# A change to a kernel

A Trainium2 kernel in Tile for eight cores. Each change is traced through the code before it is run; then its result is given, and at the end why.

## The inputs

From the reference program:

~~~python
D_MODEL = 2048
BATCH = 1
SEQ = 512
DEPTH = 1
GRID_W = 64
ROPE_THETA = 10000.0
Q_BLOCK = 128
EPS = 1e-6
HEAD_DIM = 128
HA = 8
HKV = 2
G_A = HA // HKV
HB = 8
QK_NOPE = 128
QK_ROPE = 64
V_DIM = 128
KV_RANK = 512
QK_B = QK_NOPE + QK_ROPE
W_QA = HA * HEAD_DIM
W_KA = HKV * HEAD_DIM
W_VA = HKV * HEAD_DIM
W_QB = HB * QK_B
W_CKV = KV_RANK
W_KPE = QK_ROPE
W_IN = W_QA + W_KA + W_VA + W_QB + W_CKV + W_KPE
MIX_A = HA * HEAD_DIM
MIX_B = HB * V_DIM
MIX_W = MIX_A + MIX_B
D_FF = 4 * D_MODEL
N_MOD = 6
kernel_name = "hybrid_gqa_mla_axialrope_block"
_drawn_inputs = setup_float32
def setup_float32(seed: int = 0) -> dict:
    key = jax.random.key(0)
    ks = jax.random.split(key, 20)
    f = jnp.float32
    def w(k, shape, fan_in):
        return jax.random.normal(k, shape, f) * (fan_in ** -0.5)
    def gain(k, shape):
        return 1.0 + 0.05 * jax.random.normal(k, shape, f)
    L = DEPTH
    return {
        "x": jax.random.normal(ks[0], (BATCH, SEQ, D_MODEL), f),
        "c": jax.random.normal(ks[1], (BATCH, D_MODEL), f),
        "w_ada": w(ks[2], (L, D_MODEL, N_MOD * D_MODEL), D_MODEL),
        "b_ada": 0.02 * jax.random.normal(ks[3], (L, N_MOD * D_MODEL), f),
        "g_pre_attn": gain(ks[4], (L, D_MODEL)),
        "w_in": w(ks[5], (L, D_MODEL, W_IN), D_MODEL),
        "g_q_a": gain(ks[6], (L, HEAD_DIM)),
        "g_k_a": gain(ks[7], (L, HEAD_DIM)),
        "g_ckv": gain(ks[8], (L, KV_RANK)),
        "w_kv_b": w(ks[9], (L, KV_RANK, HB * (QK_NOPE + V_DIM)), KV_RANK),
        "g_out_a": gain(ks[10], (L, MIX_A)),
        "g_out_b": gain(ks[11], (L, MIX_B)),
        "w_out": w(ks[12], (L, MIX_W, D_MODEL), MIX_W),
        "g_post_attn": gain(ks[13], (L, D_MODEL)),
        "g_pre_mlp": gain(ks[14], (L, D_MODEL)),
        "w_mlp_in": w(ks[15], (L, D_MODEL, D_FF), D_MODEL),
        "w_mlp_out": w(ks[16], (L, D_FF, D_MODEL), D_FF),
        "g_post_mlp": gain(ks[17], (L, D_MODEL)),
    }
def setup_float32(seed=0):
    import zlib
    import numpy as np
    out = dict(_drawn_inputs(seed))
    spreads = {}
    factors = {'g_pre_attn': 7.518,
     'g_q_a': 8.0,
     'g_k_a': 8.0,
     'g_ckv': 3.505,
     'g_out_a': 3.224,
     'g_out_b': 3.352}
    for name, (base, spread) in spreads.items():
        noise = np.random.default_rng([zlib.crc32(name.encode()), seed]).standard_normal(out[name].shape)
        drawn = base * np.exp(spread * noise) if base else spread * noise
        out[name] = __import__('jax').numpy.asarray(drawn.astype(out[name].dtype))
    for name, factor in factors.items():
        out[name] = (out[name] * factor).astype(out[name].dtype)
    return out
def setup_inputs():
    return {k: jnp.asarray(v).astype(jnp.bfloat16) for k, v in setup_float32(0).items()}
~~~

## The kernel

This version passes the check below. Parts that the changes do not touch are left out, as marked.

~~~python
import numpy as np
import ml_dtypes
import concourse.bass as bass
from concourse import mybir
BF = mybir.dt.bfloat16
F32 = mybir.dt.float32
ALU = mybir.AluOpType
ACT = mybir.ActivationFunctionType
AX = mybir.AxisListType
RG = [list(range(8))]
ALL = ("core_a", "core_b", "hbm")
EPS = 1e-6
def input_shard_spec():
    return {
        "w_kv_b": (None, None, ALL),
        "w_mlp_in": (None, None, ALL),
        "w_mlp_out": (None, ALL, None),
    }
def _rope_np(dim):
    t = np.arange(512)
    row, col = (t // 64).astype(np.float32), (t % 64).astype(np.float32)
    half = dim // 2
    inv = np.float32(10000.0) ** (-np.arange(0, half, 2, dtype=np.float32) / np.float32(half))
    ar, ac = row[:, None] * inv, col[:, None] * inv
    ang = np.concatenate([ar, ar, ac, ac], axis=-1).astype(np.float32)
    def lay(a):
        return a.reshape(4, 128, dim).transpose(1, 0, 2).reshape(128, 4 * dim)
    return lay(np.cos(ang)).astype(np.float32), lay(np.sin(ang)).astype(np.float32)
def kernel(tc, ins, outs):
    nc = tc.nc
    V, S, G, T = nc.vector, nc.scalar, nc.gpsimd, nc.tensor
    out = outs[0]
    def gate(later, *earlier, sync=True):
        kind = mybir.DependencyClass.Sync if sync else mybir.DependencyClass.NoSync
        for e in earlier:
            tc.add_manual_dep(later.ins, e.ins.name, mybir.DependencyInfo(kind, mybir.DependencyReason.DATA), reason="pace")
    p = np.arange(128)
    ident = np.eye(128, dtype=np.float32)
    selY = np.zeros((128, 2, 32), np.float32)
    for t in range(2):
        for i in range(16):
            selY[np.arange(8) * 16 + i, t, t * 16 + i] = 1
    selX = np.zeros((8, 128, 2, 32), np.float32)
    for k in range(8):
# ... lines 45 to 53 left out
    d_cb = nc.inline_tensor(cb, name="c_bf")
    d_cf = nc.inline_tensor(cf, name="c_f32")
    d_tab = nc.inline_tensor(ctab, name="c_tab")
    d_sx = nc.inline_tensor(selX.reshape(1024, 64).astype(ml_dtypes.bfloat16), name="c_selx")
    pid = nc.sync.partition_id()
# ... lines 59 to 61 left out
    with es:
# ... lines 63 to 65 left out
        K = 1024
        def ov(shape, dt, name, kb):
            return ovp.tile(shape, dt, name=name, tag=name, offset=int(kb * K))
        def st(shape, dt=BF, name=None, tag=None, bufs=1):
            return sb.tile(shape, dt, name=name, tag=tag or name, bufs=bufs)
        def ps(name, shape, dt=F32, tag="acc"):
            return psp.tile(shape, dt, name=name, tag=tag, bufs={"acc": 4, "tp": 2, "sm": 2}[tag])
        def xchg(pairs, stream, **kw):
            with tc.collective(replica_groups=RG, shared_outs=[o[:] for o, _ in pairs], sems=len(pairs), stream=stream) as cc:
                incs = [cc.remote_dma_broadcast_einops(o[:], i, remote_sem=s, **kw) for (o, i), s in zip(pairs, cc.sems)]
                trig = list(cc.triggers)
                for (o, _), s, n in zip(pairs, cc.sems, incs):
                    cc.wait_inc(s, n, acquire=[o[:]])
            return trig
        nc.scalar.preload_act_table_set("natural_log_exp_and_others")
        ET = mybir.EngineType
        es.enter_context(tc.manual_schedule(engines={ET.PE, ET.Activation, ET.DVE, ET.Pool}))
        DS = nc.sync.dma_start
        ct = st([128, 16], BF, "ct")
        DS(out=ct[:], in_=ins["c"][0, :].rearrange("(p j) -> p j", j=16))
        consb = st([128, 192], BF, "consb")
        DS(out=consb[:, 0:128], in_=d_cb[:, 0:128])
        x = ov([128, 4, 2048], BF, "x", 0)
        xin = ins["x"][0].rearrange("(t p) d -> p t d", p=128)
        DS(out=x[:, 0, :], in_=xin[:, 0, :])
        consf = st([128, 129], F32, "consf")
        wa = ins["w_ada"][0].rearrange("(p j) n -> p j n", j=16)
        ada1 = [ov([128, 4, 512], BF, f"ada1_{k}", 64 + 4 * k) for k in range(4)]
        bsl = st([128, 6], BF, "bsl")
        ba = ins["b_ada"][0]
        for k in range(4):
            DS(out=ada1[k][:, :, 0:256], in_=wa[:, 4 * k:4 * k + 4, bass.ds(pid * 256, 256)])
            DS(out=ada1[k][:, :, 256:512], in_=wa[:, 4 * k:4 * k + 4, bass.ds(pid * 256 + 2048, 256)])
            if k == 0:
                DS(out=consf[:, 0:1], in_=d_cf[:, 0:1])
                DS(out=bsl[:, 0:2], in_=ba[bass.ds(pid * 256, 256)].rearrange("(j p) -> p j", p=128))
                DS(out=bsl[:, 2:4], in_=ba[bass.ds(pid * 256 + 2048, 256)].rearrange("(j p) -> p j", p=128))
                DS(out=bsl[:, 4:6], in_=ins["g_pre_attn"][0, bass.ds(pid * 256, 256)].rearrange("(j p) -> p j", p=128))
# ... lines 104 to 112 left out
        s16 = consf[:, 0:1]
        def rstd(o, ss, n, w):
            tmp = st([128, w], F32, "rstdtmp%d" % w, bufs=2)
            S.activation(tmp[:], ss, ACT.Ln, bias=eps[:, 0:1], scale=1.0 / n)
            S.activation(o, tmp[:], ACT.Exp, scale=-0.5)
# ... lines 118 to 131 left out
        crep = st([128, 16, 32], BF, "crep")
        V.tensor_copy(crep[:, :, 0:16], chi[:].unsqueeze(2).broadcast_to([128, 16, 16]))
        V.tensor_copy(crep[:, :, 16:32], clo[:].unsqueeze(2).broadcast_to([128, 16, 16]))
        def matvec(tiles, name):
            acc = ps("mv_" + name, [128, 512], tag="sm")
            for k in range(4):
                for q in range(4):
                    T.matmul(acc[32 * q:32 * q + 32, :], lhsT=crep[:, 4 * k + q, :], rhs=tiles[k][:, q, :],
                             start=(k == 0), stop=(k == 3))
            rows = ov([128, 512], F32, "mvrows" + name, {"b0": 29, "b1": 113}[name])
            V.tensor_copy(rows[:], acc[:])
            return rows
        n_ev = [0]
        def evac(o, i, scale=None, e=None):
            n_ev[0] += 1
            if e == "S" or (e is None and n_ev[0] % 2):
                if scale is None:
                    return S.copy(o, i)
                return S.activation(o, i, ACT.Copy, scale=scale)
            if scale is None:
                return V.tensor_copy(o, i)
            return V.tensor_scalar(o, i, scale, None, ALU.mult)
        xT = ov([128, 16, 512], BF, "xT", 16)
        ssx = st([128, 4], F32, "ssx")
        rx = st([128, 4], F32, "rx")
        junkx = ov([128, 2048], BF, "junkx", 32)
        junk = st([128, 512], BF, "junk")
        def xsq(t):
            S.activation(junkx[:], x[:, t, :], ACT.Square, accum_out=ssx[:, t:t + 1])
        def xtr(t, gs, e):
            for g in gs:
                tp = ps("xtp", [128, 4, 128], BF, tag="acc")
                for c in range(4):
                    T.transpose(tp[:, c, :], x[:, t, (4 * g + c) * 128:(4 * g + c + 1) * 128], identb)
                evac(xT[:, 4 * g:4 * g + 4, 128 * t:128 * t + 128], tp[:], e=e[g % len(e)])
# ... lines 167 to 185 left out
        V.tensor_copy(shbf[:].rearrange("p (r j) -> p r j", j=2), modall[:, :, 0:2])
        shrep = [shbf[:, c:c + 1].broadcast_to([128, 128]) for c in range(16)]
        W = ov([128, 16, 520], BF, "W", 96)
        wi = ins["w_in"][0].rearrange("(c p) n -> p c n", p=128)
        for k in range(2):
            cs = slice(8 * k, 8 * k + 8)
            for d in (DS(out=W[:, cs, 0:64], in_=wi[:, cs, bass.ds(pid * 64 + 1024, 64)]),
                      DS(out=W[:, cs, 64:128], in_=wi[:, cs, bass.ds(pid * 64 + 3072, 64)]),
                      DS(out=W[:, cs, 128:136], in_=wi[:, cs, bass.ds(pid * 8 + 3584, 8)])):
                gate(d, mpsw)
        gqk = st([128, 2, 128], BF, "gqk")
        DS(out=gqk[:, 0, :], in_=ins["g_q_a"][0, :].partition_broadcast(128))
        DS(out=gqk[:, 1, :], in_=ins["g_k_a"][0, :].partition_broadcast(128))
        selX_ = st([128, 2, 32], BF, "selX")
        DS(out=selX_[:].rearrange("p a b -> p (a b)"), in_=d_sx[bass.ds(pid * 128, 128), :])
        tab = ov([128, 1536], F32, "tab", 112.5)
        DS(out=tab[:], in_=d_tab[:, :])
        DS(out=W[:, :, 136:264], in_=wi[:, :, bass.ds(pid * 128, 128)])
        DS(out=W[:, :, 264:520], in_=wi[:, :, bass.ds(pid * 192 + 1536, 256)])
        gcolf = st([128, 2], F32, "gcolf")
        gckvf = st([128, 4], F32, "gckvf")
        for c in range(16):
            evac(xT[:, c, :], xT[:, c, :], modall[:, c // 2, 2 + c % 2:3 + c % 2], e="V")
        xsq(2)
        xsq(3)
        rstd(rx[:], ssx[:], 2048, 4)
        t_cA = tab[:, 0:512].rearrange("p (t d) -> p t d", t=4)
        t_sA = tab[:, 512:1024].rearrange("p (t d) -> p t d", t=4)
        t_cB = tab[:, 1024:1280].rearrange("p (t d) -> p t d", t=4)
        t_sB = tab[:, 1280:1536].rearrange("p (t d) -> p t d", t=4)
        gtab = [ov([128, 4, 128], F32, f"gtab{k}", 118.5 + 2 * k) for k in range(4)]
        for k in range(2):
            gb = gqk[:, k, :].unsqueeze(1).broadcast_to([128, 4, 128])
            V.tensor_tensor(gtab[2 * k][:], t_cA, gb, ALU.mult)
            V.tensor_tensor(gtab[2 * k + 1][:], t_sA, gb, ALU.mult)
        psS = [ps(f"psS{t}", [128, 136]) for t in range(4)]
        bps = ps("bps", [128, 136], tag="sm")
        for c in range(16):
            T.matmul(bps[:], lhsT=shrep[c], rhs=W[:, c, 0:136], start=(c == 0), stop=(c == 15))
# ... lines 225 to 229 left out
        for t in range(4):
            kvw = V.scalar_tensor_tensor(kvs[:, t, :], psS[t][:], rx[:, t:t + 1], bias[:, 0:136], ALU.mult, ALU.add)
        kvg = ov([128, 8, 4, 136], BF, "kvg", 134.5)
        kvtrig = xchg([(kvg, kvs[:])], None, repeat="R p t f -> S p R t f")
        def proj(c0, c1, nm, tag):
            bp = ps("b" + nm, [128, c1 - c0], tag="sm")
            for c in range(16):
                T.matmul(bp[:], lhsT=shrep[c], rhs=W[:, c, c0:c1], start=(c == 0), stop=(c == 15))
            S.copy(bias[:, c0:c1], bp[:])
            def run(t):
                acc = ps("p" + nm, [128, c1 - c0], tag=tag)
                for c in range(16):
                    T.matmul(acc[:], lhsT=xT[:, c, 128 * t:128 * t + 128], rhs=W[:, c, c0:c1], start=(c == 0), stop=(c == 15))
                return acc
            return run
        big = []
        def bulk(first=None, lag=3, **kw):
            d = DS(**kw)
            if first is not None:
                gate(d, first)
            if len(big) >= lag:
                gate(d, big[-lag])
            big.append(d)
            return d
        gcol = st([128, 2], BF, "gcol")
        gate(DS(out=gcol[:, 0:1], in_=ins["g_out_a"][0, bass.ds(pid * 128, 128)].unsqueeze(1)), kvtrig[0])
        gate(DS(out=gcol[:, 1:2], in_=ins["g_out_b"][0, bass.ds(pid * 128, 128)].unsqueeze(1)), kvtrig[0])
        gckv = st([128, 4], BF, "gckv")
        gate(DS(out=gckv[:], in_=ins["g_ckv"][0].rearrange("(j p) -> p j", p=128)), kvtrig[0])
        bcol = st([128, 4, 2], BF, "bcol")
        gcol3 = st([128, 3, 2], BF, "gcol3")
        for k, m in enumerate((2, 3, 4, 5)):
            gate(DS(out=bcol[:, k, :], in_=ba[bass.ds(pid * 256 + 2048 * m, 256)].rearrange("(j p) -> p j", p=128)), kvtrig[0])
        for k, nm in enumerate(("g_post_attn", "g_pre_mlp", "g_post_mlp")):
            gate(DS(out=gcol3[:, k, :], in_=ins[nm][0, bass.ds(pid * 256, 256)].rearrange("(j p) -> p j", p=128)), kvtrig[0])
        gate(DS(out=consb[:, 128:192], in_=d_cb[:, 128:192]), kvtrig[0])
        gate(DS(out=consf[:, 1:129], in_=d_cf[:, 1:129]), kvtrig[0])
        wkv = st([128, 4, 256], BF, "wkv")
        bulk(first=kvtrig[0], out=wkv[:], in_=ins["w_kv_b"][0].rearrange("(c p) n -> p c n", p=128))
        wo = ov([128, 2, 2048], BF, "wo", 126.5)
        for h in range(2):
            bulk(first=kvtrig[0], out=wo[:, h, :], in_=ins["w_out"][0, bass.ds(pid * 128 + 1024 * h, 128), :])
        ada2 = []
        for gcp in range(2):
            tiles = [ov([128, 4, 512], BF, f"ada2_{gcp}_{k}", 64 + 16 * gcp + 4 * k) for k in range(4)]
            for k in range(4):
                for mm in range(2):
                    off = 2048 * (2 + 2 * gcp + mm)
                    bulk(out=tiles[k][:, :, 256 * mm:256 * mm + 256], in_=wa[:, 4 * k:4 * k + 4, bass.ds(pid * 256 + off, 256)])
            ada2.append(tiles)
        W1 = [ov([128, 8, 1024], BF, "W1a", 32), ov([128, 8, 1024], BF, "W1b", 48)]
        w1in = ins["w_mlp_in"][0].rearrange("(c p) n -> p c n", p=128)
        for c in range(16):
            bulk(out=W1[c // 8][:, c % 8, :], in_=w1in[:, c, :], lag=4)
        def rope(o, src, ctab_, stab_, D, E, nm, rs=None):
            a = st([128, 4, D], F32, "ropeA%d" % D, bufs=1)
            b = st([128, 4, D], F32, "ropeB%d" % D, bufs=1)
            if rs is None:
                E.tensor_tensor(a[:], src, ctab_, ALU.mult)
                E.tensor_tensor(b[:], src, stab_, ALU.mult)
            else:
                for t in range(4):
                    E.scalar_tensor_tensor(a[:, t, :], src[:, t, :], rs[:, t:t + 1], ctab_[:, t, :], ALU.mult, ALU.mult)
                    E.scalar_tensor_tensor(b[:, t, :], src[:, t, :], rs[:, t:t + 1], stab_[:, t, :], ALU.mult, ALU.mult)
            f = D // 4
            av = a[:].rearrange("p t (h w f) -> p (t h) w f", w=2, f=f)
            bv = b[:].rearrange("p t (h w f) -> p (t h) w f", w=2, f=f)
            oview = o.rearrange("p t (h w f) -> p (t h) w f", w=2, f=f)
            E.tensor_tensor(oview[:, :, 0, :], av[:, :, 0, :], bv[:, :, 1, :], ALU.subtract)
            E.tensor_tensor(oview[:, :, 1, :], av[:, :, 1, :], bv[:, :, 0, :], ALU.add)
        def tpose4(dst, src, D, e):
            tp = ps("tp4", [128, 512], BF, tag="tp")
            for t in range(4):
                T.transpose(tp[0:D, 128 * t:128 * t + 128], src(t), identb)
            evac(dst, tp[0:D, :], e=e)
        qaf = ov([128, 4, 128], F32, "qaf", 144)
        qproj = proj(136, 264, "qa", "acc")
        for t in range(4):
            acc = qproj(t)
            V.scalar_tensor_tensor(qaf[:, t, :], acc[:], rx[:, t:t + 1], bias[:, 136:264], ALU.mult, ALU.add)
        xown = st([128, 2, 512], BF, "xown")
        def xownf(hf, e):
            gp = ps("xo", [128, 512], tag="sm")
            for t in range(2):
                for q in range(4):
                    T.matmul(gp[32 * q:32 * q + 32, :], lhsT=selX_[:, t, :], rhs=x[:, 2 * hf + t, 512 * q:512 * q + 512], start=(t == 0), stop=(t == 1))
            evac(xown[:, hf, :], gp[:], e=e)
        ssq = st([128, 4], F32, "ssq")
        rq = st([128, 4], F32, "rq")
        for t in range(4):
            S.activation(junk[:, 0:128], qaf[:, t, :], ACT.Square, accum_out=ssq[:, t:t + 1])
        rstd(rq[:], ssq[:], 128, 4)
        scA = st([128, 4], F32, "scA")
        nscA = st([128, 4], F32, "nscA")
        S.activation(scA[:], rq[:], ACT.Copy, scale=128 ** -0.5)
        S.activation(nscA[:], rq[:], ACT.Copy, scale=-(128 ** -0.5))
        qar = st([128, 4, 128], BF, "qar")
        rope(qar[:], qaf[:], gtab[0][:], gtab[1][:], 128, V, "qa")
        qn = st([128, 4, 128], BF, "qn")
        qpf = ov([128, 4, 64], F32, "qpf", 146)
        qprojb = proj(264, 456, "qb", "sm")
        def qbp(t):
            acc = qprojb(t)
            V.scalar_tensor_tensor(qn[:, t, :], acc[:, 0:128], rx[:, t:t + 1], bias[:, 264:392], ALU.mult, ALU.add)
            V.scalar_tensor_tensor(qpf[:, t, :], acc[:, 128:192], rx[:, t:t + 1], bias[:, 392:456], ALU.mult, ALU.add)
        qbp(0)
        ckT = ov([128, 4, 512], BF, "ckT", 151)
        def ckt(c, e):
            tp = ps("tpc", [128, 512], BF, tag="tp")
            for t in range(4):
                for o in range(2):
                    T.transpose(tp[64 * o:64 * o + 64, 128 * t:128 * t + 128], kvg[:, 2 * c + o, t, 64:128], identb)
            evac(ckT[:, c, :], tp[:], gckvf[:, c:c + 1], e=e)
        ssc = st([128, 4], F32, "ssc")
        rc = st([128, 4], F32, "rc")
        def sscf(t):
            S.activation(junk[:, 0:512].rearrange("p (r c) -> p r c", r=8), kvg[:, :, t, 64:128], ACT.Square, accum_out=ssc[:, t:t + 1])
        grp = (pidg // 4) * 2
        kaf = ov([128, 4, 128], F32, "kaf", 149)
        va = st([128, 4, 128], BF, "va")
        kpf = st([128, 4, 64], F32, "kpf")
        G.tensor_copy(kaf[:].rearrange("p t (r c) -> p r t c", r=2), kvg[:, bass.ds(grp, 2), :, 0:64])
        G.tensor_copy(kpf[:].rearrange("p t (r c) -> p r t c", r=8), kvg[:, :, :, 128:136])
        G.tensor_copy(va[:].rearrange("p t (r c) -> p r t c", r=2), kvg[:, bass.ds(grp + 4, 2), :, 0:64])
        G.tensor_copy(gckvf[:], gckv[:])
        kpr = st([128, 4, 64], BF, "kpr")
        rope(kpr[:], kpf[:], t_cB, t_sB, 64, G, "kp")
        ssk = st([128, 4], F32, "ssk")
        rk = st([128, 4], F32, "rk")
        for t in range(4):
            S.activation(junk[:, 0:128], kaf[:, t, :], ACT.Square, accum_out=ssk[:, t:t + 1])
        rstd(rk[:], ssk[:], 128, 4)
        kar = st([128, 4, 128], BF, "kar")
        ckt(0, "S")
        sscf(0)
        rope(kar[:], kaf[:], gtab[2][:], gtab[3][:], 128, V, "ka", rk)
        ckt(1, "S")
        qaT = st([128, 512], BF, "qaT")
        kaT = st([128, 512], BF, "kaT")
        tpose4(qaT[:], lambda t: qar[:, t, :], 128, "V")
        qbp(1)
        sscf(1)
        sscf(2)
        ckt(2, "S")
        tpose4(kaT[:], lambda t: kar[:, t, :], 128, "V")
        sscf(3)
        rstd(rc[:], ssc[:], 512, 4)
        G.tensor_copy(gcolf[:], gcol[:])
        kvb = st([128, 4, 256], BF, "kvb")
        def kvmm(t, e):
            acc = ps("kvps", [128, 256], tag=("sm", "tp")[t % 2])
            for c in range(4):
                T.matmul(acc[:], lhsT=ckT[:, c, 128 * t:128 * t + 128], rhs=wkv[:, c, :], start=(c == 0), stop=(c == 3))
            evac(kvb[:, t, :], acc[:], rc[:, t:t + 1], e=e)
        kpT = st([64, 512], BF, "kpT")
        knT = st([128, 512], BF, "knT")
        qnT = st([128, 512], BF, "qnT")
        qpT = st([64, 512], BF, "qpT")
        qpr = st([128, 4, 64], BF, "qpr")
        grows = ov([128, 4, 512], BF, "grows", 96)
        msend = st([128, 4, 2], F32, "msend")
        mgat = st([128, 8, 4, 2], F32, "mgat")
        mgb = st([128, 8, 4, 2], BF, "mgb")
        def gates_col(gcp, rows):
            mp = ps("mp", [128, 4], tag="tp")
            for k in range(4):
                T.matmul(mp[:, k:k + 1], lhsT=rows[:, 128 * k:128 * k + 128], rhs=s16, start=True, stop=True)
            V.tensor_tensor(msend[:, 2 * gcp:2 * gcp + 2, :].rearrange("p a b -> p (a b)"), mp[:], bcol[:, 2 * gcp:2 * gcp + 2, :].rearrange("p a b -> p (a b)"), ALU.add)
        def gates_send():
            V.tensor_tensor(msend[:, 0, :], msend[:, 0, :], gcol3[:, 0, :], ALU.mult)
            V.scalar_tensor_tensor(msend[:, 2, :], msend[:, 2, :], 1.0, gcol3[:, 1, :], ALU.add, ALU.mult)
            V.tensor_tensor(msend[:, 3, :], msend[:, 3, :], gcol3[:, 2, :], ALU.mult)
            xchg([(mgat, msend[:])], None, repeat="R p a b -> S p R a b")
        def gates_bc(m):
            if m == 0:
                V.tensor_copy(mgb[:], mgat[:])
            gp = ps("gp", [128, 512], tag="sm")
            for j in range(4):
                for q in range(4):
                    T.matmul(gp[32 * q:32 * q + 32, 128 * j:128 * j + 128], lhsT=mgb[:, 2 * q + j // 2, m, j % 2:j % 2 + 1].broadcast_to([128, 32]),
                             rhs=identb, start=True, stop=True)
            evac(grows[:, m, :], gp[:])
# ... lines 412 to 414 left out
        def score(u):
            h, t = u // 4, u % 4
            qs = slice(128 * t, 128 * t + 128)
            s_ps = ps("s_ps", [128, 512])
            if h == 0:
                T.matmul(s_ps[:], lhsT=qaT[:, qs], rhs=kaT[:], start=True, stop=True)
            else:
                T.matmul(s_ps[:], lhsT=qnT[:, qs], rhs=knT[:], start=True, stop=False)
                T.matmul(s_ps[:], lhsT=qpT[:, qs], rhs=kpT[:], start=False, stop=True)
            mx = st([128, 1], F32, "mx", bufs=4)
            V.reduce_max(mx[:], s_ps[:], axis=AX.X)
            nm = st([128, 1], F32, "nm", bufs=4)
            V.tensor_scalar(nm[:], mx[:], nscA[:, t:t + 1] if h == 0 else -scB, None, ALU.mult)
            P = st([128, 512], BF, "P", bufs=4)
            ls = st([128, 1], F32, "ls", bufs=8)
            S.activation(P[:], s_ps[:], ACT.Exp, bias=nm[:, 0:1], scale=scA[:, t:t + 1] if h == 0 else scB, accum_out=ls[:, 0:1])
            Ps[u] = (P, ls)
        def trans(u, e):
            h, t = u // 4, u % 4
            P, ls = Ps[u]
            if t % 2 == 0:
                PTs[u // 2] = st([128, 4, 256], BF, "PT", bufs=2)
            tp = ps("tpp", [128, 4, 128], BF, tag="tp")
            for c in range(4):
                T.transpose(tp[:, c, :], P[:, 128 * c:128 * c + 128], identb)
            evac(PTs[u // 2][:, :, 128 * (t % 2):128 * (t % 2) + 128], tp[:], e=e)
            V.reciprocal(rls[:, h, t:t + 1], ls[:])
        def pv(g):
            h = g // 2
            o_ps = ps("o_ps", [128, 256], tag="sm")
            for c in range(4):
                T.matmul(o_ps[:], lhsT=va[:, c, :] if h == 0 else kvb[:, c, 128:256], rhs=PTs[g][:, c, :], start=(c == 0), stop=(c == 3))
            oT = st([128, 256], BF, "oT", bufs=3)
            sq = st([128, 256], BF, "sq", bufs=3)
            V.tensor_scalar(oT[:], o_ps[:], gcolf[:, h:h + 1], None, ALU.mult)
            S.activation(sq[:], o_ps[:], ACT.Square)
            zs = [ov([128, 2050], BF, f"zs{g}{tt}", (0, 0, 8.125, 80.5)[g] + 4.0625 * tt) for tt in range(2)]
            oTs[g] = (oT, sq, zs)
        def zproj(g, tt, tag="acc"):
            h = g // 2
            oT, sq, zs = oTs[g]
            t = 2 * (g % 2) + tt
            r = rls[:, h, t:t + 1]
            sp = ps("ssp", [128, 1], tag="tp")
            T.matmul(sp[:], lhsT=sq[:, 128 * tt:128 * tt + 128], rhs=ones[:, 0:1], start=True, stop=True)
            V.tensor_scalar(zs[tt][:, 2048:2049], sp[:], r, r, ALU.mult, ALU.mult)
            V.tensor_copy(zs[tt][:, 2049:2050], ones[:, 0:1])
            for n in range(4):
                acc = ps("zacc", [128, 512], tag=tag)
                T.matmul(acc[:], lhsT=oT[:, 128 * tt:128 * tt + 128], rhs=wo[:, h, 512 * n:512 * n + 512], start=True, stop=True)
                evac(zs[tt][:, 512 * n:512 * n + 512], acc[:], r)
        ZR = [[16.25, 20.375, 24.5, 104], [64, 68.125, 72.25, 76.375]]
        def zsend(hf):
            pairs = []
            for h in range(2):
                zs = oTs[2 * h + hf][2]
                zr = [ov([128, 2050], BF, f"zr{h}{hf}{tt}", ZR[hf][2 * h + tt]) for tt in range(2)]
                pairs += [(zr[tt], zs[tt][:]) for tt in range(2)]
                zrs[2 * h + hf] = zr
            xchg(pairs, "z", rearrange="R (S i) c -> S (R i) c")
        def row_ss(src):
            ss = st([128, 1], F32, "rr", bufs=2)
            S.activation(junk[:], src, ACT.Square, accum_out=ss[:])
            hp = ps("hp", [128, 1], tag="tp")
            T.matmul(hp[:], lhsT=hhf, rhs=ss[:], start=True, stop=True)
            return hp
        def rstdb(o, ss, b):
            tmp = st([128, 1], F32, "rstdtmp1", bufs=2)
            S.activation(tmp[:], ss, ACT.Ln, bias=b[:, 0:1], scale=1.0 / 2048)
            S.activation(o, tmp[:], ACT.Exp, scale=-0.5)
        x1s, h2g = {}, {}
        htrig = []
        def post(hf):
            ssz = ps("ssz", [128, 2], tag="tp")
            psz = []
            for h in range(2):
                zr = zrs[2 * h + hf]
                pz = ps(f"pz{h}", [128, 512], tag="sm")
                for tt in range(2):
                    for q in range(4):
                        T.matmul(pz[32 * q:32 * q + 32, :], lhsT=selYb[:, tt, :], rhs=zr[tt][:, 512 * q:512 * q + 512], start=(tt == 0), stop=(tt == 1))
                for tt in range(2):
                    for q in range(4):
                        T.matmul(ssz[32 * q:32 * q + 32, h:h + 1], lhsT=selYb[:, tt, :], rhs=zr[tt][:, 2048:2049], start=(tt == 0), stop=(tt == 1))
                psz.append(pz)
            za = ov([128, 512], F32, f"za{hf}", 89 + 2 * hf)
            S.copy(za[:], psz[0][:])
            lab = st([128, 2], F32, "lab", bufs=2)
            S.activation(lab[:], ssz[:], ACT.Ln, bias=eps[:, 0:1], scale=1.0 / 1024)
            ebias = st([128, 1], F32, "ebias", bufs=2)
            V.tensor_scalar(ebias[:], ssz[:, 1:2], EPS / 1024, EPS * EPS, ALU.mult, ALU.add)
            rat = st([128, 1], F32, "rat", bufs=2)
            V.tensor_tensor(rat[:], lab[:, 1:2], lab[:, 0:1], ALU.subtract)
            S.activation(rat[:], rat[:], ACT.Exp, scale=0.5)
            zt = ov([128, 512], F32, f"zt{hf}", 155)
            V.scalar_tensor_tensor(zt[:], za[:], rat[:, 0:1], psz[1][:], ALU.mult, ALU.add)
            yield
            rz = st([128, 1], F32, "rz", bufs=2)
            hp = row_ss(zt[:])
            V.tensor_tensor(zt[:], zt[:], grows[:, 0, :], ALU.mult)
            rstdb(rz[:], hp[:], ebias)
            x1 = ov([128, 512], F32, f"x1_{hf}", 151 + 2 * hf)
            V.scalar_tensor_tensor(x1[:], zt[:], rz[:, 0:1], xown[:, hf, :], ALU.mult, ALU.add)
            x1s[hf] = x1
            yield
            r2 = st([128, 1], F32, "r2", bufs=2)
            hp = row_ss(x1[:])
            V.tensor_tensor(zt[:], x1[:], grows[:, 2, :], ALU.mult)
            rstdb(r2[:], hp[:], eps)
            h2 = st([128, 512], BF, "h2", bufs=1)
            V.scalar_tensor_tensor(h2[:], zt[:], r2[:, 0:1], grows[:, 1, :], ALU.mult, ALU.add)
            yield
            tp = ps("h2tp", [128, 4, 128], BF, tag="tp")
            for j in range(4):
                T.transpose(tp[:, j, :], h2[:, 128 * j:128 * j + 128], identb)
            hs = st([128, 4, 128], BF, "h2s", bufs=2)
            S.copy(hs[:, 0:2, :], tp[:, 0:2, :])
            V.tensor_copy(hs[:, 2:4, :], tp[:, 2:4, :])
            hg = ov([128, 8, 4, 128], BF, f"h2g{hf}", (112.5, 134.5)[hf])
            htrig.extend(xchg([(hg, hs[:])], "h", repeat="R p j f -> S p R j f"))
            h2g[hf] = hg
        uT = ov([128, 8, 512], BF, "uT", 142.5)
        def mlp1(hf, m):
            acc = ps("uacc", [128, 256])
            for q in range(4):
                for j in range(4):
                    kc = 4 * q + j
                    T.matmul(acc[:].rearrange("p (r f) -> p r f", r=8), lhsT=W1[kc // 8][:, kc % 8, 128 * m:128 * m + 128],
                             rhs=h2g[hf][:, :, j, 32 * q:32 * q + 32], start=(kc == 0), stop=(kc == 15))
            ur = st([128, 256], BF, "ur", bufs=2)
            S.activation(ur[:].rearrange("p (t r i) -> p r t i", t=2, r=8), acc[:].rearrange("p (r t i) -> p r t i", r=8, t=2), ACT.Relu)
            V.tensor_tensor(uT[:, m, 256 * hf:256 * hf + 256], ur[:], ur[:], ALU.mult)
# ... lines 547 to 562 left out
        def ysum(hf, ns):
            if hf not in ypss:
                ypss[hf] = ps(f"Y{hf}", [128, 512], tag="sm")
            for tt in range(2):
                for n in ns:
                    T.matmul(ypss[hf][32 * n:32 * n + 32, :], lhsT=selYb[:, tt, :], rhs=yrs[hf, n][:, tt, :], start=(tt == 0), stop=(tt == 1))
        def final(hf, yps):
# ... lines 570 to 576 left out
            for e in range(2):
                sl = slice(256 * e, 256 * e + 256)
                ob = ov([128, 256], BF, f"ob{hf}{e}", 108 + hf + 0.5 * e)
                V.scalar_tensor_tensor(ob[:], of[:, sl], ry[:, 0:1], x1s[hf][:, sl], ALU.mult, ALU.add)
                og = ov([128, 8, 256], BF, f"og{hf}{e}", (112.5, 134.5)[hf] + 4 * e)
                pairs.append((og, ob[:]))
            xchg(pairs, "o", repeat="R p f -> S p R f")
            for e in range(2):
                for q in range(4):
                    for tt in range(2):
                        r0 = 256 * hf + 128 * tt
                        eng = (nc.sync, nc.scalar)[tt] if hf else nc.sync
                        eng.dma_start(out=out[0, r0:r0 + 128, 512 * q + 256 * e:512 * q + 256 * e + 256].rearrange("(r i) c -> i r c", i=16),
                                      in_=pairs[e][0][32 * q + 16 * tt:32 * q + 16 * tt + 16, :, :])
        score(0)
        score(1)
        qbp(2)
        ckt(3, "V")
        qbp(3)
        rope(qpr[:], qpf[:], t_cB, t_sB, 64, G, "qp")
        kvmm(0, "S")
        trans(0, "V")
        kvmm(1, "V")
        trans(1, "S")
        kvmm(2, "S")
        kvmm(3, "V")
        tpose4(qnT[:], lambda t: qn[:, t, :], 128, "S")
        xownf(0, "S")
        tpose4(kpT[:], lambda t: kpr[:, t, :], 64, "V")
        pv(0)
        tpose4(knT[:], lambda t: kvb[:, t, 0:128], 128, "S")
        tpose4(qpT[:], lambda t: qpr[:, t, :], 64, "V")
        xownf(1, "S")
        score(4)
        score(5)
        zproj(0, 0)
        trans(4, "S")
        zproj(0, 1)
        trans(5, "V")
        rows0 = matvec(ada2[0], "b0")
        pv(2)
        score(2)
        score(3)
        zproj(2, 0)
        rows1 = matvec(ada2[1], "b1")
        zproj(2, 1)
        zsend(0)
        gates_col(0, rows0)
        gates_col(1, rows1)
        gates_send()
        trans(2, "S")
        trans(3, "V")
        score(6)
        score(7)
        pv(1)
        for m in range(3):
            gates_bc(m)
        trans(6, "S")
        trans(7, "V")
        p0, p1 = post(0), post(1)
        next(p0, None)
        pv(3)
        next(p0, None)
        zproj(1, 0)
        next(p0, None)
        next(p0, None)
        zproj(1, 1)
        zproj(3, 0)
        zproj(3, 1)
        zsend(1)
        W2 = [ov([128, 4, 2048], BF, f"W2_{k}", 16 * k) for k in range(2)]
        w2in = ins["w_mlp_out"][0].rearrange("(c p) n -> p c n", p=128)
        def w2load(k):
            for m in range(4):
                bulk(first=htrig[k] if m < 3 else None, out=W2[k][:, m, :], in_=w2in[:, 4 * k + m, :])
        w2load(0)
        gates_bc(3)
        for m in range(8):
            mlp1(0, m)
            if 2 <= m <= 5:
                next(p1, None)
        w2load(1)
        for m in range(8):
# ... lines 660 to 672 left out
~~~

## The check

Each version is built for the chip and then run in the instruction-level simulator with its race detector on. The run must end, and the outputs must be finite and agree with the reference within bounds. A version can fail by a data race, a semaphore race, a deadlock, NaN or inf, wrong values, a read of memory that it has not written, or a refusal by the build. The simulator fills memory that was never written with NaN and refuses most reads of bytes that still belong to an earlier tile. Tile gives a tile its slot at its first write; tiles of one tag take their slots in the order in which the code first writes them, while other ready work may be reordered; a deadlock over slots is found when the kernel is built.

## Change 1, to the kernel above

~~~diff
--- before.py
+++ after.py
@@ -24,7 +24,9 @@
     ar, ac = row[:, None] * inv, col[:, None] * inv
     ang = np.concatenate([ar, ar, ac, ac], axis=-1).astype(np.float32)
     def lay(a):
-        return a.reshape(4, 128, dim).transpose(1, 0, 2).reshape(128, 4 * dim)
+        d = a.shape[1] // 2
+        a = a.reshape(4, 128, 2 * d)
+        return np.concatenate([a[:, :, 0:d // 2].transpose(1, 0, 2).reshape(128, -1), a[0, :, d:d + d // 2]], 1)
     return lay(np.cos(ang)).astype(np.float32), lay(np.sin(ang)).astype(np.float32)
 def kernel(tc, ins, outs):
     nc = tc.nc
@@ -84,7 +86,7 @@
         ct = st([128, 16], BF, "ct")
         DS(out=ct[:], in_=ins["c"][0, :].rearrange("(p j) -> p j", j=16))
         consb = st([128, 192], BF, "consb")
-        DS(out=consb[:, 0:128], in_=d_cb[:, 0:128])
+        DS(out=consb[:], in_=d_cb[:, :])
         x = ov([128, 4, 2048], BF, "x", 0)
         xin = ins["x"][0].rearrange("(t p) d -> p t d", p=128)
         DS(out=x[:, 0, :], in_=xin[:, 0, :])
@@ -138,7 +140,7 @@
                 for q in range(4):
                     T.matmul(acc[32 * q:32 * q + 32, :], lhsT=crep[:, 4 * k + q, :], rhs=tiles[k][:, q, :],
                              start=(k == 0), stop=(k == 3))
-            rows = ov([128, 512], F32, "mvrows" + name, {"b0": 29, "b1": 113}[name])
+            rows = ov([128, 512], F32, "mvrows" + name, {"b0": 147, "b1": 155}[name])
             V.tensor_copy(rows[:], acc[:])
             return rows
         n_ev = [0]
@@ -198,8 +200,20 @@
         DS(out=gqk[:, 1, :], in_=ins["g_k_a"][0, :].partition_broadcast(128))
         selX_ = st([128, 2, 32], BF, "selX")
         DS(out=selX_[:].rearrange("p a b -> p (a b)"), in_=d_sx[bass.ds(pid * 128, 128), :])
-        tab = ov([128, 1536], F32, "tab", 112.5)
+        tab = ov([128, 480], F32, "tab", 112.5)
         DS(out=tab[:], in_=d_tab[:, :])
+        gcol = st([128, 2], BF, "gcol")
+        DS(out=gcol[:, 0:1], in_=ins["g_out_a"][0, bass.ds(pid * 128, 128)].unsqueeze(1))
+        DS(out=gcol[:, 1:2], in_=ins["g_out_b"][0, bass.ds(pid * 128, 128)].unsqueeze(1))
+        gckv = st([128, 4], BF, "gckv")
+        DS(out=gckv[:], in_=ins["g_ckv"][0].rearrange("(j p) -> p j", p=128))
+        bcol = st([128, 4, 2], BF, "bcol")
+        gcol3 = st([128, 3, 2], BF, "gcol3")
+        for k in range(2):
+            DS(out=bcol[:, :, k], in_=ba.rearrange("(m d) -> m d", m=6)[2:6, bass.ds(pid * 256 + 128 * k, 128)].rearrange("m p -> p m"))
+        for k, nm in enumerate(("g_post_attn", "g_pre_mlp", "g_post_mlp")):
+            DS(out=gcol3[:, k, :], in_=ins[nm][0, bass.ds(pid * 256, 256)].rearrange("(j p) -> p j", p=128))
+        DS(out=consf[:, 1:129], in_=d_cf[:, 1:129])
         DS(out=W[:, :, 136:264], in_=wi[:, :, bass.ds(pid * 128, 128)])
         DS(out=W[:, :, 264:520], in_=wi[:, :, bass.ds(pid * 192 + 1536, 256)])
         gcolf = st([128, 2], F32, "gcolf")
@@ -209,15 +223,25 @@
         xsq(2)
         xsq(3)
         rstd(rx[:], ssx[:], 2048, 4)
-        t_cA = tab[:, 0:512].rearrange("p (t d) -> p t d", t=4)
-        t_sA = tab[:, 512:1024].rearrange("p (t d) -> p t d", t=4)
-        t_cB = tab[:, 1024:1280].rearrange("p (t d) -> p t d", t=4)
-        t_sB = tab[:, 1280:1536].rearrange("p (t d) -> p t d", t=4)
         gtab = [ov([128, 4, 128], F32, f"gtab{k}", 118.5 + 2 * k) for k in range(4)]
+        def expand(E, o, k, d, g):
+            f = d // 4
+            k0 = k * 160 if d == 128 else 320 + k * 80
+            row = tab[:, k0:k0 + 4 * f].rearrange("p (t f) -> p t f", f=f)
+            col = tab[:, k0 + 4 * f:k0 + 5 * f].unsqueeze(1).broadcast_to([128, 4, f])
+            for h, src in enumerate((row, col)):
+                for w in range(2):
+                    e = 2 * h + w
+                    dst = o[:, :, f * e:f * e + f]
+                    if g is None:
+                        E.tensor_copy(dst, src)
+                    else:
+                        E.tensor_tensor(dst, src, g[:, f * e:f * e + f].unsqueeze(1).broadcast_to([128, 4, f]), ALU.mult)
+        tB = [st([128, 4, 64], F32, f"tB{k}") for k in range(2)]
         for k in range(2):
-            gb = gqk[:, k, :].unsqueeze(1).broadcast_to([128, 4, 128])
-            V.tensor_tensor(gtab[2 * k][:], t_cA, gb, ALU.mult)
-            V.tensor_tensor(gtab[2 * k + 1][:], t_sA, gb, ALU.mult)
+            for m in range(2):
+                expand(V, gtab[2 * k + m], m, 128, gqk[:, k, :])
+        t_cB, t_sB = tB[0][:], tB[1][:]
         psS = [ps(f"psS{t}", [128, 136]) for t in range(4)]
         bps = ps("bps", [128, 136], tag="sm")
         for c in range(16):
@@ -230,6 +254,8 @@
         for t in range(4):
             kvw = V.scalar_tensor_tensor(kvs[:, t, :], psS[t][:], rx[:, t:t + 1], bias[:, 0:136], ALU.mult, ALU.add)
         kvg = ov([128, 8, 4, 136], BF, "kvg", 134.5)
+        for m in range(2):
+            expand(G, tB[m], m, 64, None)
         kvtrig = xchg([(kvg, kvs[:])], None, repeat="R p t f -> S p R t f")
         def proj(c0, c1, nm, tag):
             bp = ps("b" + nm, [128, c1 - c0], tag="sm")
@@ -251,19 +277,6 @@
                 gate(d, big[-lag])
             big.append(d)
             return d
-        gcol = st([128, 2], BF, "gcol")
-        gate(DS(out=gcol[:, 0:1], in_=ins["g_out_a"][0, bass.ds(pid * 128, 128)].unsqueeze(1)), kvtrig[0])
-        gate(DS(out=gcol[:, 1:2], in_=ins["g_out_b"][0, bass.ds(pid * 128, 128)].unsqueeze(1)), kvtrig[0])
-        gckv = st([128, 4], BF, "gckv")
-        gate(DS(out=gckv[:], in_=ins["g_ckv"][0].rearrange("(j p) -> p j", p=128)), kvtrig[0])
-        bcol = st([128, 4, 2], BF, "bcol")
-        gcol3 = st([128, 3, 2], BF, "gcol3")
-        for k, m in enumerate((2, 3, 4, 5)):
-            gate(DS(out=bcol[:, k, :], in_=ba[bass.ds(pid * 256 + 2048 * m, 256)].rearrange("(j p) -> p j", p=128)), kvtrig[0])
-        for k, nm in enumerate(("g_post_attn", "g_pre_mlp", "g_post_mlp")):
-            gate(DS(out=gcol3[:, k, :], in_=ins[nm][0, bass.ds(pid * 256, 256)].rearrange("(j p) -> p j", p=128)), kvtrig[0])
-        gate(DS(out=consb[:, 128:192], in_=d_cb[:, 128:192]), kvtrig[0])
-        gate(DS(out=consf[:, 1:129], in_=d_cf[:, 1:129]), kvtrig[0])
         wkv = st([128, 4, 256], BF, "wkv")
         bulk(first=kvtrig[0], out=wkv[:], in_=ins["w_kv_b"][0].rearrange("(c p) n -> p c n", p=128))
         wo = ov([128, 2, 2048], BF, "wo", 126.5)
@@ -279,34 +292,54 @@
             ada2.append(tiles)
         W1 = [ov([128, 8, 1024], BF, "W1a", 32), ov([128, 8, 1024], BF, "W1b", 48)]
         w1in = ins["w_mlp_in"][0].rearrange("(c p) n -> p c n", p=128)
-        for c in range(16):
-            bulk(out=W1[c // 8][:, c % 8, :], in_=w1in[:, c, :], lag=4)
-        def rope(o, src, ctab_, stab_, D, E, nm, rs=None):
+        def w1load(k, first=None):
+            for c in range(8):
+                bulk(first=first if c < 4 else None, out=W1[k][:, c, :], in_=w1in[:, 8 * k + c, :], lag=4)
+        w1load(0)
+        def rope(o, src, ctab_, stab_, D, E, ts, rs=None):
+            n = len(ts)
+            sl = slice(ts[0], ts[-1] + 1)
             a = st([128, 4, D], F32, "ropeA%d" % D, bufs=1)
             b = st([128, 4, D], F32, "ropeB%d" % D, bufs=1)
             if rs is None:
-                E.tensor_tensor(a[:], src, ctab_, ALU.mult)
-                E.tensor_tensor(b[:], src, stab_, ALU.mult)
+                E.tensor_tensor(a[:, 0:n], src[:, sl], ctab_[:, sl], ALU.mult)
+                E.tensor_tensor(b[:, 0:n], src[:, sl], stab_[:, sl], ALU.mult)
             else:
-                for t in range(4):
+                for t in ts:
                     E.scalar_tensor_tensor(a[:, t, :], src[:, t, :], rs[:, t:t + 1], ctab_[:, t, :], ALU.mult, ALU.mult)
                     E.scalar_tensor_tensor(b[:, t, :], src[:, t, :], rs[:, t:t + 1], stab_[:, t, :], ALU.mult, ALU.mult)
             f = D // 4
-            av = a[:].rearrange("p t (h w f) -> p (t h) w f", w=2, f=f)
-            bv = b[:].rearrange("p t (h w f) -> p (t h) w f", w=2, f=f)
-            oview = o.rearrange("p t (h w f) -> p (t h) w f", w=2, f=f)
+            av = a[:, 0:n].rearrange("p t (h w f) -> p (t h) w f", w=2, f=f)
+            bv = b[:, 0:n].rearrange("p t (h w f) -> p (t h) w f", w=2, f=f)
+            oview = o[:, sl].rearrange("p t (h w f) -> p (t h) w f", w=2, f=f)
             E.tensor_tensor(oview[:, :, 0, :], av[:, :, 0, :], bv[:, :, 1, :], ALU.subtract)
             E.tensor_tensor(oview[:, :, 1, :], av[:, :, 1, :], bv[:, :, 0, :], ALU.add)
-        def tpose4(dst, src, D, e):
+        def tpose4(dst, src, D, e, ts=(0, 1, 2, 3)):
             tp = ps("tp4", [128, 512], BF, tag="tp")
-            for t in range(4):
+            a, b = 128 * ts[0], 128 * ts[-1] + 128
+            for t in ts:
                 T.transpose(tp[0:D, 128 * t:128 * t + 128], src(t), identb)
-            evac(dst, tp[0:D, :], e=e)
+            evac(dst[:, a:b], tp[0:D, a:b], e=e)
         qaf = ov([128, 4, 128], F32, "qaf", 144)
-        qproj = proj(136, 264, "qa", "acc")
-        for t in range(4):
-            acc = qproj(t)
+        qproja = proj(136, 264, "qa", "acc")
+        ssq = st([128, 4], F32, "ssq")
+        rq = st([128, 4], F32, "rq")
+        scA = st([128, 4], F32, "scA")
+        nscA = st([128, 4], F32, "nscA")
+        qar = st([128, 4, 128], BF, "qar")
+        def qap(t):
+            acc = qproja(t)
             V.scalar_tensor_tensor(qaf[:, t, :], acc[:], rx[:, t:t + 1], bias[:, 136:264], ALU.mult, ALU.add)
+            S.activation(junk[:, 0:128], qaf[:, t, :], ACT.Square, accum_out=ssq[:, t:t + 1])
+        def qan(ts):
+            sl = slice(ts[0], ts[-1] + 1)
+            rstd(rq[:, sl], ssq[:, sl], 128, 2)
+            S.activation(scA[:, sl], rq[:, sl], ACT.Copy, scale=128 ** -0.5)
+            S.activation(nscA[:, sl], rq[:, sl], ACT.Copy, scale=-(128 ** -0.5))
+            rope(qar, qaf, gtab[0], gtab[1], 128, V, ts)
+        qap(0)
+        qap(1)
+        qan((0, 1))
         xown = st([128, 2, 512], BF, "xown")
         def xownf(hf, e):
             gp = ps("xo", [128, 512], tag="sm")
@@ -314,17 +347,6 @@
                 for q in range(4):
                     T.matmul(gp[32 * q:32 * q + 32, :], lhsT=selX_[:, t, :], rhs=x[:, 2 * hf + t, 512 * q:512 * q + 512], start=(t == 0), stop=(t == 1))
             evac(xown[:, hf, :], gp[:], e=e)
-        ssq = st([128, 4], F32, "ssq")
-        rq = st([128, 4], F32, "rq")
-        for t in range(4):
-            S.activation(junk[:, 0:128], qaf[:, t, :], ACT.Square, accum_out=ssq[:, t:t + 1])
-        rstd(rq[:], ssq[:], 128, 4)
-        scA = st([128, 4], F32, "scA")
-        nscA = st([128, 4], F32, "nscA")
-        S.activation(scA[:], rq[:], ACT.Copy, scale=128 ** -0.5)
-        S.activation(nscA[:], rq[:], ACT.Copy, scale=-(128 ** -0.5))
-        qar = st([128, 4, 128], BF, "qar")
-        rope(qar[:], qaf[:], gtab[0][:], gtab[1][:], 128, V, "qa")
         qn = st([128, 4, 128], BF, "qn")
         qpf = ov([128, 4, 64], F32, "qpf", 146)
         qprojb = proj(264, 456, "qb", "sm")
@@ -333,6 +355,7 @@
             V.scalar_tensor_tensor(qn[:, t, :], acc[:, 0:128], rx[:, t:t + 1], bias[:, 264:392], ALU.mult, ALU.add)
             V.scalar_tensor_tensor(qpf[:, t, :], acc[:, 128:192], rx[:, t:t + 1], bias[:, 392:456], ALU.mult, ALU.add)
         qbp(0)
+        qpr = st([128, 4, 64], BF, "qpr")
         ckT = ov([128, 4, 512], BF, "ckT", 151)
         def ckt(c, e):
             tp = ps("tpc", [128, 512], BF, tag="tp")
@@ -353,7 +376,7 @@
         G.tensor_copy(va[:].rearrange("p t (r c) -> p r t c", r=2), kvg[:, bass.ds(grp + 4, 2), :, 0:64])
         G.tensor_copy(gckvf[:], gckv[:])
         kpr = st([128, 4, 64], BF, "kpr")
-        rope(kpr[:], kpf[:], t_cB, t_sB, 64, G, "kp")
+        rope(kpr, kpf, t_cB, t_sB, 64, G, (0, 1, 2, 3))
         ssk = st([128, 4], F32, "ssk")
         rk = st([128, 4], F32, "rk")
         for t in range(4):
@@ -362,12 +385,13 @@
         kar = st([128, 4, 128], BF, "kar")
         ckt(0, "S")
         sscf(0)
-        rope(kar[:], kaf[:], gtab[2][:], gtab[3][:], 128, V, "ka", rk)
+        rope(kar, kaf, gtab[2], gtab[3], 128, V, (0, 1, 2, 3), rk)
         ckt(1, "S")
         qaT = st([128, 512], BF, "qaT")
         kaT = st([128, 512], BF, "kaT")
-        tpose4(qaT[:], lambda t: qar[:, t, :], 128, "V")
+        tpose4(qaT[:], lambda t: qar[:, t, :], 128, "V", (0, 1))
         qbp(1)
+        rope(qpr, qpf, t_cB, t_sB, 64, G, (0, 1))
         sscf(1)
         sscf(2)
         ckt(2, "S")
@@ -385,7 +409,6 @@
         knT = st([128, 512], BF, "knT")
         qnT = st([128, 512], BF, "qnT")
         qpT = st([64, 512], BF, "qpT")
-        qpr = st([128, 4, 64], BF, "qpr")
         grows = ov([128, 4, 512], BF, "grows", 96)
         msend = st([128, 4, 2], F32, "msend")
         mgat = st([128, 8, 4, 2], F32, "mgat")
@@ -448,7 +471,7 @@
             sq = st([128, 256], BF, "sq", bufs=3)
             V.tensor_scalar(oT[:], o_ps[:], gcolf[:, h:h + 1], None, ALU.mult)
             S.activation(sq[:], o_ps[:], ACT.Square)
-            zs = [ov([128, 2050], BF, f"zs{g}{tt}", (0, 0, 8.125, 80.5)[g] + 4.0625 * tt) for tt in range(2)]
+            zs = [ov([128, 2050], BF, f"zs{g}{tt}", (134.5, 0, 48, 80.5)[g] + 4.0625 * tt) for tt in range(2)]
             oTs[g] = (oT, sq, zs)
         def zproj(g, tt, tag="acc"):
             h = g // 2
@@ -463,7 +486,8 @@
                 acc = ps("zacc", [128, 512], tag=tag)
                 T.matmul(acc[:], lhsT=oT[:, 128 * tt:128 * tt + 128], rhs=wo[:, h, 512 * n:512 * n + 512], start=True, stop=True)
                 evac(zs[tt][:, 512 * n:512 * n + 512], acc[:], r)
-        ZR = [[16.25, 20.375, 24.5, 104], [64, 68.125, 72.25, 76.375]]
+        ztrig = []
+        ZR = [[64, 68.0625, 72.125, 151], [16.25, 20.375, 24.5, 104.0625]]
         def zsend(hf):
             pairs = []
             for h in range(2):
@@ -471,7 +495,7 @@
                 zr = [ov([128, 2050], BF, f"zr{h}{hf}{tt}", ZR[hf][2 * h + tt]) for tt in range(2)]
                 pairs += [(zr[tt], zs[tt][:]) for tt in range(2)]
                 zrs[2 * h + hf] = zr
-            xchg(pairs, "z", rearrange="R (S i) c -> S (R i) c")
+            ztrig.extend(xchg(pairs, "z", rearrange="R (S i) c -> S (R i) c"))
         def row_ss(src):
             ss = st([128, 1], F32, "rr", bufs=2)
             S.activation(junk[:], src, ACT.Square, accum_out=ss[:])
@@ -590,56 +614,63 @@
                                       in_=pairs[e][0][32 * q + 16 * tt:32 * q + 16 * tt + 16, :, :])
         score(0)
         score(1)
-        qbp(2)
         ckt(3, "V")
-        qbp(3)
-        rope(qpr[:], qpf[:], t_cB, t_sB, 64, G, "qp")
         kvmm(0, "S")
+        tpose4(qnT[:], lambda t: qn[:, t, :], 128, "V", (0, 1))
+        kvmm(1, "S")
+        kvmm(2, "V")
+        tpose4(kpT[:], lambda t: kpr[:, t, :], 64, "V")
+        kvmm(3, "S")
+        tpose4(qpT[:], lambda t: qpr[:, t, :], 64, "V", (0, 1))
+        tpose4(knT[:], lambda t: kvb[:, t, 0:128], 128, "S")
         trans(0, "V")
-        kvmm(1, "V")
-        trans(1, "S")
-        kvmm(2, "S")
-        kvmm(3, "V")
-        tpose4(qnT[:], lambda t: qn[:, t, :], 128, "S")
-        xownf(0, "S")
-        tpose4(kpT[:], lambda t: kpr[:, t, :], 64, "V")
-        pv(0)
-        tpose4(knT[:], lambda t: kvb[:, t, 0:128], 128, "S")
-        tpose4(qpT[:], lambda t: qpr[:, t, :], 64, "V")
-        xownf(1, "S")
         score(4)
         score(5)
-        zproj(0, 0)
+        trans(1, "S")
+        pv(0)
+        qap(2)
+        zproj(0, 0, "sm")
         trans(4, "S")
+        trans(5, "V")
+        pv(2)
+        rows0 = matvec(ada2[0], "b0")
         zproj(0, 1)
-        trans(5, "V")
-        rows0 = matvec(ada2[0], "b0")
-        pv(2)
+        zproj(2, 0)
+        zproj(2, 1)
+        zsend(0)
+        w1load(1, ztrig[-1])
+        qap(3)
+        qbp(2)
+        qan((2, 3))
+        qbp(3)
+        rope(qpr, qpf, t_cB, t_sB, 64, G, (2, 3))
+        tpose4(qaT[:], lambda t: qar[:, t, :], 128, "V", (2, 3))
+        tpose4(qnT[:], lambda t: qn[:, t, :], 128, "S", (2, 3))
         score(2)
         score(3)
-        zproj(2, 0)
         rows1 = matvec(ada2[1], "b1")
-        zproj(2, 1)
-        zsend(0)
         gates_col(0, rows0)
         gates_col(1, rows1)
         gates_send()
+        tpose4(qpT[:], lambda t: qpr[:, t, :], 64, "V", (2, 3))
+        score(6)
+        score(7)
+        xownf(0, "S")
+        p0, p1 = post(0), post(1)
         trans(2, "S")
         trans(3, "V")
-        score(6)
-        score(7)
         pv(1)
+        next(p0, None)
         for m in range(3):
             gates_bc(m)
         trans(6, "S")
         trans(7, "V")
-        p0, p1 = post(0), post(1)
-        next(p0, None)
         pv(3)
         next(p0, None)
-        zproj(1, 0)
+        xownf(1, "V")
         next(p0, None)
         next(p0, None)
+        zproj(1, 0)
         zproj(1, 1)
         zproj(3, 0)
         zproj(3, 1)
~~~

### Trace

1. The diff, in order.
 - `lay` packs a table into 5f columns per partition; `tab` shrinks to [128, 480].
 - `consb` loads whole at the start; gcol, gckv, bcol, gcol3 and `consf[:, 1:129]` load earlier, without the `kvtrig[0]` gate.
 - mvrows move to 147 and 155 KiB.
 - `expand` builds gtab on VectorE and tB on GpSimd.
 - `w1load(k)` splits the W1 load; W1b is gated on `ztrig[-1]`.
 - `rope`, `tpose4`, `qap` and `qan` work on subsets of t.
 - zs offsets become 134.5, 0, 48, 80.5; ZR becomes [64, 68.0625, 72.125, 151] and [16.25, 20.375, 24.5, 104.0625].
 - The main sequence is reordered; `rows1` now comes after `zsend(0)`, and the t = 2, 3 projections are delayed.

2. Does the packed table hold the right values? For dim 128, d = 64 and f = 32. `ang` is [ar, ar, ac, ac], each part 32 wide. `a[:, :, 0:32]` gives 4 × 32 = 128 row columns and `a[0, :, 64:96]` gives 32 column values, 160 in all. The column angle depends on t % 64, and 128 is a multiple of 64, so tile 0 serves all four tiles. Sizes are 160 + 160 + 80 + 80 = 480. `k0` is 0, 160, 320, 400, in the order of the old slices cA, sA, cB, sB. The concatenation of `ctab` is among lines left out. For e = 0..3, `dst` covers 32e to 32e + 32 and the gain slice matches. The values agree.

3. Is tB written before use? `expand(G, tB[m], m, 64, None)` stands ahead of the first `rope(kpr, ...)` on the same engine, and the tiles give Tile a tracked dependency. All operands are SBUF, legal for GpSimd.

4. Do the early loads keep their meaning? `bcol[:, :, k]` receives ba[2048m + 256·pid + 128k + p] for m = 2..5, exactly the old (m, j) element with j = k. The gate on `kvtrig[0]` was pacing; the destinations are fresh named tiles with no previous owner. Their readers come later through tile dependencies.

5. Is `rope` right on subsets? With ts = (2, 3), n = 2, sl = 2:4; a and b fill 0:2, and `oview` is `o[:, 2:4]`. The rs branch indexes a by t itself, but its only call uses (0, 1, 2, 3). `tpose4` with (2, 3) writes and copies columns 256 to 512 only, so no unwritten PSUM is read. `rstd(..., 128, 2)` makes a [128, 2] temporary. These close.

6. Are xT, W and x still intact for the delayed projections? `qap(3)` and `qbp(3)` read xT (16 to 32) and W (96 to 112.25). The old b0 at 29 would lie inside xT, but it moved to 147. grows at 96 is first written in `gates_bc`, after `qbp(3)`; zr of hf 1 at 16.25 comes with `zsend(1)`. x (0 to 16) is last read by `xownf(1, "V")`, ahead of `zproj(1, 0)`, which writes zs1 at 0. These orders are consistent.

7. Other overlays before the z exchange. zs0 at 134.5 to 142.57 lies on kvg (134.5 to 143); the last kvg read is `ckt(3, "V")` or earlier, before `zproj(0, 0, "sm")`. zs2 at 48 to 56.07 lies in W1b, whose load follows `zsend(0)`. b0 at 147 to 149 sits between qpf (ends at 147) and kaf (starts at 149). zr at 64 to 76.13 lies on ada2_0, whose last read is `matvec(ada2[0], "b0")`, earlier in the code.

8. Rotating slots. P has 4: scores 0, 1, 4, 5 fill them, trans 0, 1, 4, 5 release them before scores 2, 3, 6, 7. PT has 2: groups 0 and 2 are read by `pv(0)` and `pv(2)` before `trans(2)`, and `pv(1)` precedes `trans(6)`. `zproj(0, 0, "sm")` evacuates each bank right after its matmul, so two sm slots suffice.

9. The fourth zr of hf 0 (h = 1, tt = 1) is at 151. Its shape is [128, 2050] bf16, 2050 × 2 = 4100 bytes. Start 151 × 1024 = 154624, end 158724. mvrowsb1 starts at 155 × 1024 = 158720. Do they share bytes? Yes: 158720 to 158724, four bytes per partition. The other placements use a spacing of 4.0625 KiB, which covers 4100 bytes; this pair is spaced 4 KiB.

10. Do their lifetimes overlap? zr is first written by the exchange of `zsend(0)`. Its last readers are the matmuls of `post(0)` up to its first `yield`: `rhs=zr[tt][:, 512 * q:512 * q + 512]` and `rhs=zr[tt][:, 2048:2049]`. They run at the first `next(p0, None)`, after `pv(1)`. `rows1 = matvec(ada2[1], "b1")` stands between, and so does `gates_col(1, rows1)`, which reads it. So zr is live over the whole life of rows1.

11. What follows for the queues? TensorE, ScalarE, VectorE and GpSimd are under `manual_schedule`, so their instructions keep code order. `V.tensor_copy(rows[:], acc[:])` needs the bytes at 155, hence the release of zr at 151. That release needs the matmuls of `post(0)`. On TensorE these stand behind `T.matmul(mp[:, k:k + 1], lhsT=rows[...], rhs=s16, ...)` of `gates_col(1, rows1)`, which needs that copy. The cycle is: copy, zr release, post(0) matmul, gates_col matmul, copy.

12. Could rows1 take its bytes before zr does? The exchange needs the evacuations of `zproj(2, 1)`. The rows1 copy is behind those of them that run on VectorE, and further behind `qap(3)`, `qbp(2)`, `qan((2, 3))`, `qbp(3)`, two transposes and scores 2 and 3. The exchange becomes ready well before, so zr has the slot first. An independent scheduling of the exchange could in principle differ, but nothing printed delays it.

13. Two other neighbours of 151 and 155 close: x1_0 at 151 and zt0 at 155 are written by VectorE in `post(0)` after the matmuls that read zr, with no later reader of zr. zr at 104.0625 ends at 108.07 and touches ob at 108, written only in `final`, after `post(1)` has read zr.

14. Weighing. Table values, subset indices, early loads and the other overlays hold. The four shared bytes between zr at 151 and mvrowsb1 at 155 put a slot wait in a cycle with TensorE's code order. The forecast is a deadlock over slots found at the build; the remaining doubt is whether the exchange takes its slot first.

Verdict before the run: it deadlocks (chance of passing: 17 in 100).

### Result

The version deadlocked.

~~~text
concourse.bass_interp.DeadlockException: Deadlock detected!
Tile mvrowsb1_1181 (needed by I-1182, InstTensorCopy from kernel.py::144) is waiting for a slot of tag 'mvrowsb1' (without tag= or offset=, a tile's tag is its name) of pool 'ov' (bufs=1); live tiles on the bytes of that tag's free slots: zr101_1044.
If tiles on the same bytes must be live at the same time, give one of them other bytes, for example with offset= or a larger ring window.
Core 0, ins I-1188, InstTensorTensor from kernel.py::420 deadlocked waiting for instruction I-1182, InstTensorCopy from kernel.py::144 to start in instruction I-1188
Core 0, ins I-1190, InstMatmult from kernel.py::419 deadlocked waiting for instruction I-1182, InstTensorCopy from kernel.py::144 to complete in instruction I-1190
Core 0, ins I-1191, InstMatmult from kernel.py::419 deadlocked waiting for instruction I-1182, InstTensorCopy from kernel.py::144 to complete in instruction I-1191
Core 0, ins I-1191, InstMatmult from kernel.py::419 deadlocked waiting for instruction I-1190, InstMatmult from kernel.py::419 to start in instruction I-1191
Core 0, ins I-1192, InstMatmult from kernel.py::419 deadlocked waiting for instruction I-1191, InstMatmult from kernel.py::419 to start in instruction I-1192
Core 0, ins I-1193, InstMatmult from kernel.py::419 deadlocked waiting for instruction I-1190, I
~~~

## Trying a fix

Steps 9 to 11 found this: zr101_1044 is the zr at 151 and mvrowsb1_1181 the tile at 155, sharing bytes 158720 to 158724. I-1182 is the copy; I-1190 and I-1191 are gates_col matmuls. A repair must separate the ranges; the message is cut.

~~~diff
--- before.py
+++ after.py
@@ -488,5 +488,5 @@
                 evac(zs[tt][:, 512 * n:512 * n + 512], acc[:], r)
         ztrig = []
-        ZR = [[64, 68.0625, 72.125, 151], [16.25, 20.375, 24.5, 104.0625]]
+        ZR = [[64, 68.0625, 72.125, 150.9375], [16.25, 20.375, 24.5, 104.0625]]
         def zsend(hf):
             pairs = []
~~~

The tile now covers bytes 154560 to 158660, so it ends 60 bytes below mvrowsb1 at 158720. It gains the tail of kaf, whose readers all precede zsend(0). uT ends at 150.5 KiB, still below it, and x1_0 follows the zr reads as before. The pool does not grow. The remaining risk is a second slot or race fault in the reordered sequence, which this deadlock hid, or one resting on left-out lines. Chance of passing: 84 in 100.

The patched version passed the check.

The run confirms that separate bytes for the two tiles let the build finish and the check pass; the patched version was not run on a chip. The patch cures the fault and gives up no part of the change; it adds a wait on `kaf`. "A repair must separate the ranges" is too strong: `rows1` ahead of `zsend(0)` would also break the cycle, because `zr` would then wait for the matmuls of `gates_col(1, rows1)`, and these need nothing from the exchange. Another place is the offset of `mvrowsb1`.

## Why change 1 failed

The rule, from the message: tiles live at the same time need different bytes. Here it decides because `manual_schedule` keeps TensorE in code order, so a slot wait cannot be passed by the later matmuls that would end it.

In the passing kernel two things protected these lines: `mvrowsb1` stood at 113, away from the fourth `zr` at 104, and `rows1` came before `zsend(0)`.

On a chip. The build stops while the instructions are being ordered, so no program exists and nothing reaches a chip.

The trace in hindsight. The cause was reached. Step 9 decided it with its byte sum, and steps 10 and 11 closed the cycle.

Two statements are false. Step 9 says "The other placements use a spacing of 4.0625 KiB"; the second row of `ZR` goes 16.25, 20.375, 24.5, which is 4.125 KiB.

Step 12 says "An independent scheduling of the exchange could in principle differ". It could not: of overlapping tiles placed by offset, Tile keeps the first writes in program order, and `zsend(0)` stands before `rows1`. The message agrees by listing the `zr` tile as live. In step 13, "written only in `final`, after `post(1)` has read `zr`" rests on left-out lines, where the calls of `final` stand. Step 2 names its left-out `ctab` line. The patched version passed with both unchanged.

To carry over. When a change moves hand-placed tiles or reorders their first writes, add up each tile's end in bytes, odd widths such as 2050 elements included. For any pair that overlaps, check that no use of the earlier tile queues, on an engine kept in code order, behind a write or read of the later tile or behind anything that waits for one.
